# A change to a kernel

A Trainium2 kernel in raw Bass. Each change is traced through the code before it is run; then its result is given, and at the end why.

## The inputs

From the reference program:

~~~python
D_MODEL = 1024
BATCH = 1
SEQ = 256
DEPTH = 2
N_META = 16
EXPAND = 2
D_INNER = EXPAND * D_MODEL
BLOCK = 128
ROPE_THETA = 10000.0
EPS = 1e-6
NEG_INF = -1e30
MLA_HEADS = 8
MLA_Q_RANK = 384
MLA_KV_RANK = 256
MLA_NOPE = 128
MLA_ROPE = 64
MLA_QK = MLA_NOPE + MLA_ROPE
MLA_V = 128
MLA_WIDTH = MLA_HEADS * MLA_V
SWA_HEADS = 8
SWA_KV_HEADS = 2
SWA_REP = SWA_HEADS // SWA_KV_HEADS
SWA_HEAD_DIM = 128
SWA_WINDOW = 128
SWA_WIDTH = SWA_HEADS * SWA_HEAD_DIM
SWA_KV_WIDTH = SWA_KV_HEADS * SWA_HEAD_DIM
LRU_WIDTH = D_INNER
LRU_BLOCKS = 16
LRU_BLOCK_DIM = LRU_WIDTH // LRU_BLOCKS
LRU_C = 8.0
CONV_WIDTH = 4
CONV_PAD_LEFT = 2
CONV_PAD_RIGHT = 1
EVEN_SPLITS = (MLA_Q_RANK, MLA_KV_RANK, MLA_ROPE, SWA_WIDTH, SWA_KV_WIDTH, SWA_KV_WIDTH, D_INNER)
EVEN_IN = MLA_Q_RANK + MLA_KV_RANK + MLA_ROPE + SWA_WIDTH + 2 * SWA_KV_WIDTH + D_INNER
ODD_SPLITS = (LRU_WIDTH, D_INNER)
ODD_IN = LRU_WIDTH + D_INNER
N_EVEN = (DEPTH + 1) // 2
N_ODD = DEPTH // 2
CHUNK = 64
def setup_inputs(seed=0):
    out = dict(first_inputs(seed))
    for name, value in second_inputs(seed + 1).items():
        if name != "x":
            out[name + "_2"] = value
    return out
def setup_inputs(seed=0):
    import zlib
    import numpy as np
    out = dict(_drawn_inputs(seed))
    spreads = {}
    factors = {'norm_g': 7.154,
     'mla_g_q_lat': 8.0,
     'mla_g_kv_lat': 8.0,
     'mla_g_qn': 8.0,
     'mla_g_kn': 8.0,
     'swa_g_qn': 8.0,
     'swa_g_kn': 8.0,
     'swa_sink': 8.0,
     'lru_b_a': 64.0,
     'lru_b_x': 62.419,
     'lb_logits_2': 200.0,
     'hgrn_norm_2': 200.0,
     'lru_conv_b': 8.0,
     'ffn1_norm_2': 8.0,
     'ffn1_w_gate_2': 7.73,
     'ffn1_w_up_2': 7.203,
     'ffn1_w_down_2': 7.214,
     'mix_norm_2': 36.601,
     'pool_w_2': 5.001,
     'pool_scale_2': 51.553,
     'w_pool_proj_2': 4.983,
     'ffn2_norm_2': 8.0,
     'ffn2_w_gate_2': 7.696,
     'ffn2_w_up_2': 7.245,
     'ffn2_w_down_2': 7.247,
     'w_hgrn_proj_2': 3.05}
    for name, (base, spread) in spreads.items():
        noise = np.random.default_rng([zlib.crc32(name.encode()), seed]).standard_normal(out[name].shape)
        drawn = base * np.exp(spread * noise) if base else spread * noise
        out[name] = jnp.asarray(drawn.astype(out[name].dtype))
    for name, factor in factors.items():
        out[name] = (out[name] * factor).astype(out[name].dtype)
    return out
~~~

## The kernel

This version passes the check below. Parts that the changes do not touch are left out, as marked.

~~~python
from contextlib import ExitStack, contextmanager
import numpy as np
import concourse.bass as bass
from concourse import mybir
F32 = mybir.dt.float32
F32R = mybir.dt.float32r
U32 = mybir.dt.uint32
ALU = mybir.AluOpType
ACT = mybir.ActivationFunctionType
AX_X = mybir.AxisListType.X
P = 128
D = 1024
# ... lines 13 to 15 left out
T1 = N_META + SEQ
T2 = SEQ
EPS = 1e-6
LAYERS = 2
NEVER = -1e30
RING = 6
RAW = 3
LEAD = 4
# ... lines 24 to 96 left out
def odd_place(kind, n, q=0):
    banks = [t[0] for t in ODD_TILES]
    at = [t[1:] for t in ODD_TILES].index((kind, n, q))
    older = [i for i in range(at) if banks[i] == banks[at]]
    return banks[at], ODD_TILES[older[-1]][1:] if older else None
OUT_AFTER = {1: 0, 3: 1}
NH = 8
# ... lines 104 to 106 left out
C_N0, C_N1, C_CN, C_QN, C_QR, C_KN, C_KR, C_SQ, C_SK, C_SINK, C_CW, C_CB, C_BA, C_BX, C_LAM = (
# ... lines 108 to 112 left out
        self.turn, self.slot = turn, slot
# ... lines 114 to 118 left out
class Count:
    def __init__(self, eng, sem):
        self.eng, self.sem, self.base, self.k = eng, sem, 0, 0
    def up(self, ins):
        ins.then_inc(self.sem, 1)
        self.k += 1
# ... lines 125 to 138 left out
def program(nc, stream, x0, cols, rope, mats, band, levels, inv_count, out):
    slabs = stream.shape[0]
    ncols = cols.shape[1]
    with ExitStack() as ctx:
        def sb(name, shape, dt=F32):
            return ctx.enter_context(nc.sbuf_tensor(name, shape, dt))
        def sem(name):
            return ctx.enter_context(nc.semaphore(name))
        PS = ctx.enter_context(nc.psum_tensor("PS", [P, 8, 512], F32))
        raw = sb("raw", [P, RAW, SLAB])
        w_hi = sb("w_hi", [P, RING, SLAB], F32R)
        w_lo = sb("w_lo", [P, RING, SLAB], F32R)
        X = sb("X", [P, DC, T1])
        zf = sb("zf", [P, DC, T1])
        YH = sb("YH", [P, 16, T1], F32R)
        YL = sb("YL", [P, 16, T1], F32R)
        zH, zL = YH[:, 0:DC, :], YL[:, 0:DC, :]
        cH, cL = YH[:, DC:DC + 5, :], YL[:, DC:DC + 5, :]
        hH = sb("hH", [P, 2, T1], F32R)
        hL = sb("hL", [P, 2, T1], F32R)
        rsf = sb("rsf", [P, T1])
        ident = sb("ident", [P, P])
# ... lines 161 to 166 stand in the diff
        qscale = sb("qscale", [P, 2 * NH, 3])
        gain = sb("gain", [P, 1])
        fixed = sb("fixed", [P, 1])
        eps_col = fixed[:, 0:1]
        stat = sb("stat", [P, 2, 4, 3])
        nq, nsink = sb("nq", [P, NH, 3]), sb("nsink", [P, NH])
        sg, hf = zf[:, 0:2, 0:T2], zf[:, 2:4, 0:T2]
        work = sb("work", [P, 22464])
# ... lines 175 to 185 left out
        QN, QR, KN, KR = part(NH, T1), part(4, T1), part(NH, T1), part(NH, T1)
        halves = part(2)
        QS, KS, G = part(NH, T1), part(2, T1), part(16, T1)
        PE_, SQPE, PER = part(T1), part(T1), part(T1)
        VM, VS = part(3, 1024), part(3, 256)
        at_xg = taken[0]
        XG, RT = part(2, 2, T1), part(2, T1)
        TAB = part(4, T1)
# ... lines 194 to 199 stand in the diff
        SB = [zflat[:, b * 3 * (T1 + 1):(b + 1) * 3 * (T1 + 1)].rearrange("p (a k) -> p a k", a=3) for b in range(2)]
        PT = [XG[:, :, :, :].rearrange("p a b t -> p (a b) t")[:, 0:3, :], TAB[:, 0:3, :]]
        maskR, identR = [hH[:, 0, :], hH[:, 1, :], hL[:, 0, :]], hL[:, 1, 0:P]
        MASK = work[:, at_xg + 3 * T1:at_xg + 6 * T1].rearrange("p (a t) -> p a t", a=3)
        taken[0] = 0
# ... lines 205 to 212 left out
        fz, Ee, Lg, Mx, Kt, Qt, Pf, Sf = (part(HD) for _ in range(8))
# ... lines 214 to 227 left out
        cols_loaded, ident_loaded, c_loaded, x_ready = sem("cols_loaded"), sem("ident_loaded"), sem("c_loaded"), sem("x_ready")
        consts, warm_ready, zeroed = sem("consts"), sem("warm_ready"), sem("zeroed")
# ... lines 230 to 234 left out
        dve_step, act_step, pool_step = sem("dve_step"), sem("act_step"), sem("pool_step")
        lb_d, lb_a = sem("lb_d"), sem("lb_a")
        tile_out, v_out = sem("tile_out"), sem("v_out")
        c2_loaded, u2_clear = sem("c2_loaded"), sem("u2_clear")
        job_out, m_loaded = sem("job_out"), sem("m_loaded")
# ... lines 240 to 246 stand in the diff
        y_ready, yhi_ready, ylo_ready = sem("y_ready"), sem("yhi_ready"), sem("ylo_ready")
        sp_d, sp_a = sem("sp_d"), sem("sp_a")
        whole_landed, out_used = [sem(f"whole_landed{i}") for i in range(WHOLE)], sem("out_used")
        tap_done, xc_ready, lru_done, lru_out = sem("tap_done"), sem("xc_ready"), sem("lru_done"), sem("lru_out")
        gs_ready, gp_ready, li_ready, la_ready, tau_ready, sw_ready = sem("gs_ready"), sem("gp_ready"), sem("li_ready"), sem("la_ready"), sem("tau_ready"), sem("sw_ready")
# ... lines 252 to 281 left out
        def even(k):
            return Slab(0, 0).at(k)
# ... lines 284 to 288 left out
        def ring(kind, n):
            return odd(RING_ORDER.index((kind, n)))
        def odd_bank(kind, n, q=0):
            return odd_place(kind, n, q)[0]
# ... lines 293 to 314 stand in the diff
        def _(sp):
            for j in range(4):
                sp.dma_start(X[:, 2 * j:2 * j + 2, :], x0[:, 2 * j:2 * j + 2, :]).then_inc(x_loaded[j], 16)
            sp.dma_start(raw[:, 0, :], stream[0]).then_inc(landed[0], 16)
            sp.dma_start(C[:], cols).then_inc(cols_loaded, 16)
            for s in range(1, RAW):
                sp.dma_start(raw[:, s, :], stream[s]).then_inc(landed[s], 16)
            sp.dma_start(ident[:], mats[:, 2, :]).then_inc(ident_loaded, 16)
# ... lines 323 to 326 left out
            def load(n):
# ... lines 328 to 330 left out
                elif n < E_SLABS + O_RING:
# ... lines 332 to 335 left out
            def turns(a, b, behind):
                with sp.Fori(a, b) as turn:
                    for s in range(RAW):
                        sp.wait_ge(lo_ready, turn * RAW + s - RAW + 1)
                        sp.dma_start(raw[:, s, :], stream[turn * RAW + s + behind]).then_inc(landed[s], 16)
# ... lines 341 to 353 left out
        def _(pool):
            step = Count(pool, pool_step)
            pool.memset(ones[:], 1.0).then_inc(consts, 1)
            pool.memset(warm[:], 1.0).then_inc(warm_ready, 1)
            pool.memset(stat[:], 0.0).then_inc(consts, 1)
# ... lines 359 to 371 stand in the diff
                if i >= WHOLE:
                    kind, k = WHOLES[i - WHOLE]
                    if kind == "lru":
                        pool.wait_ge(lru_done, 8 * (k + 1))
# ... lines 376 to 381 left out
            step.up(pool.memset(wa[:], 0.0))
# ... lines 383 to 409 left out
        def _(act):
            step = Count(act, act_step)
            def split(s):
                act.wait_ge(landed[s.slot % RAW], (s.turn * (RING // RAW) + s.slot // RAW + 1) * 16)
                if not (isinstance(s.turn, int) and s.turn == 0):
                    act.wait_ge(w_used, s.n - RING + 1)
                act.activation(w_hi[:, s.slot, :], raw[:, s.slot % RAW, :], ACT.Copy).then_inc(hi_ready, 1)
            def norm(v, xr, T, xo):
                act.activation(warm[:, 1:2], warm[:, 0:1], ACT.Sqrt)
                for j in range(4):
# ... lines 420 to 423 left out
                    act.activation(zf[:, 2 * j:2 * j + 2, 0:T], X[:, 2 * j:2 * j + 2, xo:xo + T], ACT.Square).then_inc(sq_ready, 1)
# ... lines 425 to 427 left out
                act.activation(rsf[:, 0:T], PS[:, 6, 0:T], ACT.Sqrt, bias=eps_col, scale=1.0 / D).then_inc(root_ready, 1)
# ... lines 429 to 431 left out
            def norm_hi(v, T):
                for c in range(DC):
                    act.wait_ge(zf_ready, v * DC + c + 1)
                    act.activation(zH[:, c, 0:T], zf[:, c, 0:T], ACT.Copy).then_inc(zhi_ready, 1)
                    if v == 0 and c == 4:
                        split(Slab(0, FIRST))
            def enter(xr, col):
                def square(j):
                    act.wait_ge(x_ready, xr + j + 1)
                    act.activation(zf[:, 2 * j:2 * j + 2, 0:T2], X[:, 2 * j:2 * j + 2, XO:], ACT.Square).then_inc(xsq_ready, 1)
                def high(c):
                    act.wait_ge(x_ready, xr + c // 2 + 1)
                    act.activation(zH[:, c, 0:T2], X[:, c, XO:], ACT.Copy, scale=C[:, bass.ds(col + c, 1)]).then_inc(xhi_done, 1)
# ... lines 445 to 458 left out
            def ffn(base, f0, e):
                def turn(g, f, b, d):
                    split(g.at(LEAD))
                    if b == 0 and not d:
                        root(e)
                    split(g.at(LEAD + 1))
                    act.wait_ge(ga_ready, f + 1)
                    act.activation(sg[:, b, :], sg[:, b, :], ACT.Silu).then_inc(sg_ready, 1)
                    if d:
                        split(g.at(LEAD + 2))
                    act.wait_ge(hf_ready, f + 1)
                    act.activation(hH[:, b, 0:T2], hf[:, b, :], ACT.Copy).then_inc(hhi_ready, 1)
# ... lines 471 to 478 left out
            def mixer(lay, e):
                base = layer_slab(lay, K_MIX)
                def normed(c):
                    act.wait_ge(zf_ready, (lay + 2) * DC + c + 1)
                    act.activation(nH[:, c, 0:T2], zf[:, c, 0:T2], ACT.Copy).then_inc(zhi_ready, 1)
# ... lines 484 to 513 left out
                act.activation(Lg[:], Ee[:], ACT.Ln, bias=1.0).then_inc(fsig_ready, 1)
# ... lines 515 to 526 left out
                act.activation(Pf[:], Pf[:], ACT.Ln, bias=1.0).then_inc(mixf_ready, 1)
# ... lines 528 to 547 left out
                for j, m in enumerate(LEVELS):
# ... lines 549 to 552 left out
                    if j == 5:
                        act.wait_ge(d_ready, lay + 1)
                        act.activation(dH[:], wa[:, :, POOL_PAD:], ACT.Copy).then_inc(dhi_ready, 1)
                split(base.at(M_PW + LEAD))
                act.wait_ge(w_used, base.at(M_PW).n + 1)
                for g in range(4):
                    ps = lay * C_LAYER + C2 + C_PS + g
                    last = act.activation(pH[:, g, :], PS[:, 6 + g // 2, (g % 2) * T2:(g % 2 + 1) * T2], ACT.Copy,
                                          scale=C[:, ps:ps + 1])
# ... lines 562 to 564 left out
                act.activation(Lg[:], PS[:, 2:4, :], ACT.Square).then_inc(osq_ready, 1)
# ... lines 566 to 568 left out
                act.activation(rms[:], rms[:], ACT.Sqrt).then_inc(oroot_ready, 1)
# ... lines 570 to 572 left out
                act.activation(dH, zf[:, 4:8, 0:T2], ACT.Copy).then_inc(ghi_ready, 1)
                later(M_G + 15, False)
                for m in range(DC):
# ... lines 576 to 579 left out
                    act.activation(hH[:, m % 2, 0:T2], hf[:, m % 2, :], ACT.Copy).then_inc(mhi_ready, 1)
                split(base.at(mix_o(DC - 1) + LEAD))
            def job(s, jobs):
                split(s.at(LEAD))
                act.wait_ge(w_used, s.n + 1)
                for j, dst, rows, width in jobs:
# ... lines 586 to 615 stand in the diff
                        m1, m2 = m0 + half, m0 + 2 * half
# ... lines 617 to 626 stand in the diff
                act.wait_ge(job_out, 5)
                for c in range(5):
                    act.activation(csq[:, c, :], cf[:, c, :], ACT.Square).then_inc(csq_ready, 1)
                job(even(E_PE), [(5, PE_[:], P, T1)])
                act.wait_ge(css_done, 2)
                act.activation(RT[:, 0, :], PS[:, 0, 0:T1], ACT.Sqrt, bias=eps_col, scale=1.0 / 384)
                act.activation(RT[:, 1, :], PS[:, 1, 0:T1], ACT.Sqrt, bias=eps_col, scale=1.0 / 256).then_inc(croot_ready, 1)
                def units_at(p):
                    if p + 1 in UNIT_AT:
                        unit_squares(UNIT_AT.index(p + 1))
                    if p in UNIT_AT:
                        unit_root(UNIT_AT.index(p))
                def swa_query(i):
                    job(even(e_qs(i)), [(J_QS[i], QS[:, i, :], P, T1)])
                    units_at(e_qs(i))
                for i in range(2):
                    job(even(E_KS + i), [(J_KS + i, KS[:, i, :], P, T1)])
                    units_at(E_KS + i)
                for c in range(5):
                    act.wait_ge(cf_ready, c + 1)
                    act.activation(cH[:, c, :], cf[:, c, :], ACT.Copy).then_inc(chi_ready, 1)
# ... lines 648 to 661 left out
                act.wait_ge(qms_ready, 1)
                act.activation(qscale[:], qscale[:], ACT.Sqrt).then_inc(qroot_ready, 1)
                job(even(E_VS + 1), [(J_VS + t, VS[0:m, t, :], m, 256) for t, (_, m) in enumerate(ROWS)])
                act.preload_act_table_set("exp_and_others")
                def exps(n):
# ... lines 667 to 669 left out
                    for t, (_, m) in enumerate(ROWS):
                        act.wait_ge(nb_ready, 3 * n + t + 1)
                        act.activation(SB[b][0:m, t, 0:T1], PS[0:m, t, 0:T1], ACT.Exp, bias=stat[0:m, b, 1, t:t + 1],
                                       scale=qscale[0:m, n, t:t + 1], accum_out=stat[0:m, b, 2, t:t + 1]).then_inc(e_done, 1)
                    if kind:
                        act.activation(stat[0:96, b, 3, :], stat[0:96, b, 1, :], ACT.Exp,
                                       bias=C[0:96, C_SINK + n - NH:C_SINK + n - NH + 1]).then_inc(sink_done, 1)
                def gate(n):
                    act.wait_ge(w_used, even(E_G + n).n + 1)
                    act.activation(G[:, n, :], PS[:, 7, 0:T1], ACT.Tanh, scale=0.5).then_inc(ga_tanh, 1)
                def take_pt(n):
# ... lines 681 to 685 left out
                    act.activation(PT[b][0:80, 2, :], PS[0:80, 5, 0:T1], ACT.Copy).then_inc(pt_ready, 1)
                def high(n):
                    act.wait_ge(y_ready, n + 1)
                    if n == NH:
                        act.wait_ge(w_used, even(E_G + 15).n + 1)
                    act.activation(YH[:, y_slot(n), :], G[:, n, :], ACT.Copy).then_inc(yhi_ready, 1)
                for n in range(2 * NH):
                    split(even(E_G + n + LEAD))
                    exps(n)
                    if n == 3:
# ... lines 696 to 698 left out
                        act.activation(identR, ident[:], ACT.Copy).then_inc(mr_ready, 1)
# ... lines 700 to 703 left out
                for k in range(16):
# ... lines 705 to 707 left out
                    if k == 1:
                        act.wait_ge(sp_d, 1)
                        act.activation(sp[:, 1], sp[:, 0], ACT.Exp, scale=-1.0).then_inc(sp_a, 1)
# ... lines 711 to 716 left out
            def odd_layer():
                def tap(g, r, slab=True):
# ... lines 719 to 726 left out
                    act.activation(XC[:, g % 2, r, :], PS[:, odd_bank("u", n), 0:T1], ACT.Identity, scale=C[:, w:w + 1],
                                   bias=C[:, C_CB + n:C_CB + n + 1]).then_inc(tap_done, 1)
                def gates(g, r):
# ... lines 730 to 732 left out
                    for q in range(4):
                        act.wait_ge(lru_done, 4 * n + q + 1)
                        d = q // 2
                        bias = (C_BX if q % 2 else C_BA) + 16 * d + n
                        dst = (LI if q % 2 else LW)[:, g % 2, 2 * r + d, :]
                        act.activation(dst, PS[:, odd_bank("lru", n, q), 0:T1], ACT.Tanh, scale=0.5,
                                       bias=C[:, bias:bias + 1]).then_inc(lru_out, 1)
                def output_gate(g, r):
# ... lines 741 to 745 left out
                    act.activation(GS[:, r, :], PS[:, odd_bank("gate", n), 0:T2], ACT.Tanh, scale=0.5).then_inc(gs_ready, 1)
                def decay(g, r):
                    k = 4 * g + r
                    act.wait_ge(lru_out, 4 * k + 4)
                    for d in range(2):
                        n = 16 * d + k
                        last = act.activation(LA[:, g % 2, 2 * r + d, :], LW[:, g % 2, 2 * r + d, :], ACT.Exp, scale=sp[:, 1, n:n + 1],
                                              bias=sp[:, 1, n:n + 1])
# ... lines 754 to 762 left out
                def roots(g):
                    act.wait_ge(tau_ready, 4 * g + 4)
                    act.activation(LW[:, g % 2], LW[:, g % 2], ACT.Sqrt, scale=0.25).then_inc(sw_ready, 1)
                def last_root(r):
                    act.wait_ge(tau_ready, 4 * LAST + r + 1)
                    lw = LW[:, LAST % 2, 2 * r:2 * r + 2, :]
                    act.activation(lw, lw, ACT.Sqrt, scale=0.25).then_inc(sw_ready, 1)
# ... lines 770 to 817 left out
            for j in range(4):
                act.wait_ge(x_ready, LAYERS * 12 + XR2 - 4 + j + 1)
                act.activation(zf[:, 2 * j:2 * j + 2, 0:T2], X[:, 2 * j:2 * j + 2, XO:], ACT.Square).then_inc(xsq_ready, 1)
            act.wait_ge(xss_done, LAYERS * 3 + 1)
            act.activation(rsc, PS[:, 4, 0:2], ACT.Sqrt, bias=eps_col, scale=1.0 / D).then_inc(xroot_ready, 1)
        @block.vector
        def _(dve):
            step = Count(dve, dve_step)
            def split(s):
                dve.wait_ge(hi_ready, highs(s))
                dve.tensor_tensor(w_lo[:, s.slot, :], raw[:, s.slot % RAW, :], f32(w_hi[:, s.slot, :]),
                                  ALU.subtract).then_inc(lo_ready, 1)
# ... lines 830 to 890 left out
            def root(e, columns=False):
# ... lines 892 to 894 left out
                dve.reciprocal(rsb, rsb).then_inc(rsb_ready, 1)
                dve.wait_ge(rsb_ready, e + 1)
            def ffn(base, f0, e):
                def turn(g, f, b, d):
                    entry = b == 0 and not d
                    split(g.at(LEAD))
                    if entry:
                        root(e)
                    else:
                        split(g.at(LEAD + 1))
                    dve.wait_ge(w_used, g.n + 1)
                    dve.tensor_tensor(sg[:, b, :], PS[:, 4 + b, 0:T2], rsb, ALU.mult).then_inc(ga_ready, 1)
                    dve.wait_ge(w_used, g.n + 2)
                    dve.tensor_tensor(hf[:, b, :], PS[:, 6 + b, 0:T2], rsb, ALU.mult).then_inc(up_ready, 1)
                    dve.wait_ge(up_ready, f + 1)
                    dve.wait_ge(sg_ready, f + 1)
                    dve.tensor_tensor(hf[:, b, :], hf[:, b, :], sg[:, b, :], ALU.mult).then_inc(hf_ready, 1)
                    if d:
                        split(g.at(LEAD + 2))
                    dve.wait_ge(hhi_ready, f + 1)
                    dve.tensor_tensor(hL[:, b, 0:T2], hf[:, b, :], f32(hH[:, b, 0:T2]), ALU.subtract).then_inc(hlo_ready, 1)
                    if entry:
                        split(g.at(LEAD + 1))
# ... lines 918 to 925 left out
            def mixer(lay, e, col):
# ... lines 927 to 978 left out
                for j, m in enumerate(LEVELS):
# ... lines 980 to 991 left out
                    if j < 7:
                        dve.wait_ge(ps_ready, lay * 8 + j + 1)
                        sl, _ = tree(Sf, m)
# ... lines 995 to 997 left out
                        dve.tensor_tensor(pr, pr, pl[:, :, m - 1:m].to_broadcast([P, B, m]), ALU.add).then_inc(ps_ready, 1)
# ... lines 999 to 1018 left out
                dve.tensor_scalar(rms[:], PS[:, 0, 0:8], 4.0 / P, 4.0 * EPS, ALU.mult, ALU.add).then_inc(oms_ready, 1)
# ... lines 1020 to 1022 left out
                dve.tensor_tensor(Lg[:, :].rearrange("p (n t) -> p n t", t=P), ident[:, None, :].to_broadcast([P, 8, P]),
                                  rms[:, :, None].to_broadcast([P, 8, P]), ALU.mult).then_inc(odiag_ready, 1)
# ... lines 1025 to 1053 left out
            def middle_parts():
# ... lines 1055 to 1076 left out
                step.up(dve.tensor_scalar(lb[:, 5], lb[:, 4], 1e-18, None, ALU.max))
                dve.tensor_scalar(lb[:, 6], lb[:, 9], 1e-18, None, ALU.max).then_inc(lb_d, 1)
                step.up(dve.tensor_scalar(lb[:, 2], lb[:, 4], 0.0, NEVER, ALU.is_le, ALU.mult))
                step.step(dve.tensor_scalar(lb[:, 3], lb[:, 9], 0.0, NEVER, ALU.is_le, ALU.mult))
            def last_parts():
                dve.wait_ge(lb_a, 3)
                step.up(dve.tensor_tensor(lb[:, 7], lb[:, 7], lb[:, 2], ALU.add))
                step.step(dve.tensor_tensor(lb[:, 8], lb[:, 8], lb[:, 3], ALU.add))
                step.step(dve.tensor_tensor(lb[:, 10], lb[:, 8], lb[:, 7], ALU.subtract))
            def even_layer():
                def c_scale():
                    dve.wait_ge(croot_ready, 1)
                    step.step(dve.reciprocal(RT[:], RT[:]))
                    for c in range(5):
                        dve.scalar_tensor_tensor(cf[:, c, :], cf[:, c, :], C[:, C_CN + c:C_CN + c + 1], RT[:, c // 3, :],
                                                 ALU.mult, ALU.mult).then_inc(cf_ready, 1)
# ... lines 1093 to 1115 stand in the diff
                            step.up(dve.tensor_tensor(XG[:, v, 0, :], XG[:, v, 0, :], TAB[:, 0, :], ALU.mult))
# ... lines 1117 to 1137 stand in the diff
                        elif kind == "sq":
                            last = dve.tensor_tensor(QS[:, pair, :], ROT[v], XG[:, v], ALU.add)
                        else:
                            step.step(dve.tensor_tensor(ROT[v], ROT[v], XG[:, v], ALU.add))
                            last = dve.tensor_tensor(KS[:], ROT[v], UR, ALU.mult)
                    last.then_inc(uout_ready, 1)
                def finish_at(p):
                    if p - 1 in UNIT_AT:
                        finish(UNIT_AT.index(p - 1))
                for i in range(E_KS):
                    split(even(i + LEAD))
                step.up(dve.tensor_tensor(gain[:], C[:, C_QN:C_QN + 1], C[:, C_KN:C_KN + 1], ALU.mult))
                split(even(E_KS + LEAD))
                c_scale()
                dve.wait_ge(c_loaded, 16)
                for part_of, m0, m1 in ((3, 0, 64), (1, 0, 32), (1, 64, 96)):
                    step.up(dve.tensor_scalar(TAB[m0:m1, part_of, :], TAB[m0:m1, part_of, :], -1.0, None, ALU.mult))
                step.wait()
# ... lines 1156 to 1179 stand in the diff
                dve.wait_ge(qroot_ready, 1)
                step.step(dve.reciprocal(qscale[:], qscale[:]))
                step.up(dve.tensor_scalar(nsink[:], C[:, C_SINK:C_SINK + NH], -1.0, None, ALU.mult))
                step.up(dve.tensor_scalar(qscale[:, 0:NH], qscale[:, 0:NH], QK_SCALE[0], None, ALU.mult))
                step.step(dve.tensor_scalar(qscale[:, NH:], qscale[:, NH:], QK_SCALE[1], None, ALU.mult))
                step.step(dve.tensor_scalar(nq[:], qscale[:, NH:], -1.0, None, ALU.mult))
                def shift(n):
                    b, kind, h = n % 2, n // NH, n % NH
                    for t, (_, m) in enumerate(ROWS):
# ... lines 1189 to 1194 left out
                        else:
                            last = dve.scalar_tensor_tensor(stat[0:m, b, 1, t:t + 1], top, -1.0, qscale[0:m, n, t:t + 1], ALU.mult, ALU.mult)
# ... lines 1197 to 1208 left out
                def gate(n):
                    dve.wait_ge(ga_tanh, n + 1)
                    dve.scalar_tensor_tensor(G[:, n, :], G[:, n, :], 1.0, PS[:, 7, 0:T1], ALU.add, ALU.mult).then_inc(gate_ready, 1)
                def gated(n):
                    dve.wait_ge(pv_done, n + 1)
                    dve.wait_ge(gate_ready, n + 1)
                    dve.scalar_tensor_tensor(G[:, n, :], PS[:, 6, 0:T1], 0.5, G[:, n, :], ALU.mult, ALU.mult).then_inc(y_ready, 1)
                def low(n):
                    dve.wait_ge(yhi_ready, n + 1)
                    dve.tensor_tensor(YL[:, y_slot(n), :], G[:, n, :], f32(YH[:, y_slot(n), :]), ALU.subtract).then_inc(ylo_ready, 1)
# ... lines 1219 to 1238 left out
                for c in range(0, DC, 2):
                    if c < DC - 2:
                        dve.wait_ge(sums_ready, c // 2 + 1)
                    else:
                        dve.wait_ge(w_used, even(E_SLABS - 1).n + 1)
                    dve.tensor_tensor(X[:, c:c + 2, :], PS[:, c:c + 2, 0:T1], X[:, c:c + 2, :], ALU.add).then_inc(x_ready, 1)
            def odd_layer():
# ... lines 1246 to 1289 left out
                for n in range(STEPS):
                    g, r = n // 4, n % 4
                    inputs = [(m // 4, m % 4) for m in INPUTS_AT.get(n, ())]
                    turn = g and r == 0
# ... lines 1294 to 1313 left out
            dve.wait_ge(ident_loaded, 16)
# ... lines 1315 to 1328 left out
            dve.tensor_tensor(Lg[:, 0:T2].rearrange("p (n t) -> p n t", t=P), ident[:, None, :].to_broadcast([P, 2, P]),
                              rsc[:, :, None].to_broadcast([P, 2, P]), ALU.mult).then_inc(odiag_ready, 1)
# ... lines 1331 to 1336 left out
        def _(pe):
# ... lines 1338 to 1380 left out
            def job(j, rows=P, width=T1):
                if j >= 4:
                    pe.wait_ge(job_out, j - 3)
                return PS[0:rows, 4 + j % 4, 0:width]
            def rows3(to, x, k, m0, m, s, at, width, start, stop):
                xh, xl = x[0][:, k, m0:m0 + m], x[1][:, k, m0:m0 + m]
                wh, wl = w_hi[:, s.slot, at:at + width], w_lo[:, s.slot, at:at + width]
                pe.matmul(to, xh, wh, start=start, stop=False, skip_group_check=True)
                pe.matmul(to, xh, wl, start=False, stop=False, skip_group_check=True)
                return pe.matmul(to, xl, wh, start=False, stop=stop, skip_group_check=True)
            def even_layer():
                beside([even(i) for i in range(FIRST)], [job(i) for i in range(FIRST)], 0)
                for i in range(FIRST, 6):
                    from_z(even(i), job(i), T1)
                for c in range(5):
                    pe.wait_ge(csq_ready, c + 1)
                    last = pe.matmul(PS[:, c // 3, 0:T1], ones[:], csq[:, c, :], start=(c in (0, 3)), stop=(c in (2, 4)))
                    if c in (2, 4):
# ... lines 1399 to 1424 stand in the diff
                for i in range(2):
                    from_z(even(E_KS + i), job(J_KS + i), T1)
                    if i == 0:
                        pe.wait_ge(croot_ready, 1)
                    units_at(E_KS + i)
                def swa_query(i):
                    from_z(even(e_qs(i)), job(J_QS[i]), T1)
# ... lines 1432 to 1434 left out
                pe.wait_ge(clo_ready, 5)
                for i in range(2):
                    s = even(E_K + i)
                    pe.wait_ge(lo_ready, s.n + 1)
                    for a in range(4):
                        to = job(J_K + 4 * i + a)
# ... lines 1441 to 1446 left out
                for i in range(6):
                    s = even(E_Q + i)
                    pe.wait_ge(lo_ready, s.n + 1)
                    for a in range(2):
                        to = job(J_Q + 2 * i + a)
# ... lines 1452 to 1455 left out
                for i in range(2):
                    s = even(E_V + i)
                    pe.wait_ge(lo_ready, s.n + 1)
                    for t, (m0, m) in enumerate(ROWS):
                        to = job(J_V + 3 * i + t, m, 512)
                        for k in range(2):
                            last = rows3(to, (cH, cL), 3 + k, m0, m, s, k * 512, 512, k == 0, k == 1)
                    last.then_inc(w_used, 1)
                    units_at(E_V + i)
                for i in range(2):
                    s = even(E_VS + i)
                    pe.wait_ge(lo_ready, s.n + 1)
                    for t, (m0, m) in enumerate(ROWS):
                        to = job(J_VS + t, m, 256)
# ... lines 1470 to 1476 stand in the diff
                    if n == NH:
                        pe.wait_ge(mr_ready, 1)
                    for t, (m0, m) in enumerate(ROWS):
                        if n:
                            pe.wait_ge(e_done, 3 * (n - 1) + t + 1)
                        to = PS[0:m, t, 0:T1]
                        if kind == 0:
                            pe.matmul(to, QN[:, h, m0:m0 + m], KN[:, h, :], start=True, stop=False)
                            last = pe.matmul(to, QR[:, h // 2, m0:m0 + m], KR[:, h, :], start=False, stop=True)
                        else:
                            pe.matmul(to, QS[:, h, m0:m0 + m], KS[:, h // 4, :], start=True, stop=False)
                            last = pe.matmul(to, identR[:, 0:m], maskR[t], start=False, stop=True)
# ... lines 1489 to 1514 left out
                for k in range(16):
# ... lines 1516 to 1518 left out
                    for m in (0, 1, 2, 3, 4, 5, 7, 6) if k == 0 else range(DC):
                        if k == 0:
                            if m == 0:
                                pe.wait_ge(e_done, 3 * 2 * NH)
                            elif m == 3:
                                values(2 * NH - 1)
                            elif m == 7:
                                pe.wait_ge(gate_ready, 2 * NH)
                            elif m == 6:
                                pe.wait_ge(y_ready, 2 * NH)
# ... lines 1529 to 1532 left out
            def odd_layer():
                def tile(kind, n, q=0, width=T1):
                    bank, older = odd_place(kind, n, q)
# ... lines 1536 to 1580 left out
            def enter(base, e, banks, columns=False):
# ... lines 1582 to 1593 left out
                pe.matmul(PS[:, 0, 0:T2], ones[:], zf[:, 0, 0:T2], start=True, stop=True).then_inc(xss_done, 1)
# ... lines 1595 to 1618 left out
            def mixer(lay, e):
# ... lines 1620 to 1683 left out
                for h in range(HEADS):
                    to = PS[:, 2 + h // 2, (h % 2) * T2:(h % 2 + 1) * T2]
# ... lines 1686 to 1738 left out
            pe.matmul(PS[:, 5, 0:T2], ones[:], Lg[:, 0:T2], start=True, stop=True).then_inc(ospread_done, 1)
# ... lines 1740 to 1819 left out
def _constants():
# ... lines 1821 to 1835 left out
    bias = np.where(seen, 0.0, NEVER).astype(np.float32)
    band = np.zeros((P, 3, T1), np.float32)
    for t, (m0, m) in enumerate(ROWS):
# ... lines 1839 to 1868 left out
~~~

## The check

Each version is built for the chip and then run in the instruction-level simulator with its race detector on. The run must end, and the outputs must be finite and agree with the reference within bounds. A version can fail by a data race, a semaphore race, a deadlock, NaN or inf, wrong values, a read of memory that it has not written, or a refusal by the build. The simulator fills memory that was never written with NaN and refuses most reads of bytes that still belong to an earlier tile.

## Change 1, to the kernel above

~~~diff
--- before.py
+++ after.py
@@ -161,6 +161,7 @@
         C = sb("C", [P, ncols])
         ones = sb("ones", [P, P])
         warm = sb("warm", [P, 2])
+        pick = sb("pick", [P, 2 * NH - 1])
         lb = sb("lb", [P, 12, LAYERS, HEADS])
         sp = sb("sp", [P, 4, 32])
         rms = sb("rms", [P, 8])
@@ -194,6 +195,8 @@
         cf = G[:, 0:5, :]
         csq = zf
         usq = [zf[:, 3 * b:3 * b + 3, :] for b in range(2)]
+        ksq = [G[:, 0:4, :], G[:, 5:9, :]]
+        KROOT = rsf[0:NH, :]
         UR = zf[:, 6:8, :]
         ROT = [G[:, 12:14, :], G[:, 14:16, :]]
         zflat = zf[:, :, :].rearrange("p c t -> p (c t)")
@@ -240,7 +243,7 @@
         csq_ready, css_done, croot_ready = sem("csq_ready"), sem("css_done"), sem("croot_ready")
         cf_ready, chi_ready, clo_ready = sem("cf_ready"), sem("chi_ready"), sem("clo_ready")
         usq_ready, uss_done, ums_ready, uroot_ready, uout_ready = sem("usq_ready"), sem("uss_done"), sem("ums_ready"), sem("uroot_ready"), sem("uout_ready")
-        us_read, xg_ready, qms_ready, qroot_ready = sem("us_read"), sem("xg_ready"), sem("qms_ready"), sem("qroot_ready")
+        us_read, kroot_ready, kinv_ready, xg_ready, qms_ready, qroot_ready = sem("us_read"), sem("kroot_ready"), sem("kinv_ready"), sem("xg_ready"), sem("qms_ready"), sem("qroot_ready")
         swapped = [sem(f"swapped{b}") for b in range(2)]
         ga_tanh, gate_ready, mr_ready, sink_done, s_done, nb_ready, e_done, p_ready = sem("ga_tanh"), sem("gate_ready"), sem("mr_ready"), sem("sink_done"), sem("s_done"), sem("nb_ready"), sem("e_done"), sem("p_ready")
         t_done, pt_ready, pv_done = sem("t_done"), sem("pt_ready"), sem("pv_done")
@@ -293,22 +296,24 @@
         J_KS, J_K, J_Q, J_V, J_VS, J_END = 6, 12, 24, 36, 42, 45
         J_QS = (8, 9, 10, 11, 20, 21, 22, 23)
         EVEN_SOURCE = even_source()
-        UNITS = [("pe", 0), ("sk", 0), ("sq", 0), ("sq", 1), ("mk", 0), ("mk", 1), ("sq", 2), ("mk", 2), ("sq", 3)]
-        UNITS += [("mq", 0), ("mk", 3), ("mq", 1), ("mq", 2), ("mq", 3)]
-        UNIT_AT = (7, 9, 11, 13, 14, 16, 17, 18, 19, 21, 22, 23, 24, 25)
-        KEYS = ("sk", "mk")
+        UNITS = [("pe", 0), ("sk", 0), ("sq", 0), ("ks", 0), ("ks", 1), ("sq", 1), ("kb", 0), ("sq", 2), ("kb", 1), ("sq", 3)]
+        UNITS += [("kb", 2), ("mq", 0), ("kb", 3), ("mq", 1), ("mq", 2), ("mq", 3)]
+        UNIT_AT = (7, 9, 11, 13, 14, 15, 16, 17, 18, 19, 20, 21, 22, 23, 24, 25)
+        TURNING, QUERIES = ("pe", "sk", "sq", "mq"), ("sq", "mq")
         def y_slot(n):
             return (n + NH) % (2 * NH)
+        def count(kinds, i):
+            return sum(kind in kinds for kind, _ in UNITS[:i])
+        def sums_before(i):
+            return i - count(("pe",), i)
+        def outs_before(i):
+            return i - count(("ks",), i)
         def turns_before(i):
-            return sum(kind != "mk" for kind, _ in UNITS[:i])
+            return count(TURNING, i)
         def turn(i):
             return turns_before(i) % 2
-        def roots_before(i):
-            return sum(kind in KEYS for kind, _ in UNITS[:i])
-        def reads_before(i):
-            return sum(kind not in KEYS for kind, _ in UNITS[:i])
         def swaps_up_to(i):
-            return sum({"mk": 0, "pe": 4, "mq": 4, "sk": 2, "sq": 2}[kind]
+            return sum({"ks": 0, "kb": 0, "pe": 4, "mq": 4, "sk": 2, "sq": 2}[kind]
                        for k, (kind, _) in enumerate(UNITS[:i + 1]) if turn(k) == turn(i))
         block = ctx.enter_context(nc.Block())
         @block.sync
@@ -359,13 +364,15 @@
             pool.memset(qscale[:], 1.0).then_inc(consts, 1)
             pool.memset(halves, 0.0).then_inc(zeroed, 1)
             pool.memset(KR, 0.0).then_inc(zeroed, 1)
-            pool.wait_ge(zeroed, 2)
+            pool.memset(pick[:], 0.0).then_inc(zeroed, 1)
+            pool.wait_ge(zeroed, 3)
             for a in range(2):
                 pool.memset(halves[64 * a:64 * a + 64, a:a + 1], 1.0).then_inc(zeroed, 1)
-            pool.memset(SQPE[64:128], 0.0).then_inc(zeroed, 1)
             pool.wait_ge(zeroed, 5)
+            pool.memset(pick[:, NH - 1:NH], 1.0).then_inc(zeroed, 1)
+            pool.wait_ge(zeroed, 6)
             pool.memset(fixed[:, 0:1], EPS).then_inc(consts, 1)
-            pool.wait_ge(uout_ready, len(UNITS))
+            pool.wait_ge(uout_ready, outs_before(len(UNITS)))
             pool.dma_start(MASK, band).then_inc(m_loaded, 16)
             pool.wait_ge(x_ready, 4)
             for i in range(WHOLE_SLABS):
@@ -586,30 +593,35 @@
                     act.activation(dst, PS[0:rows, 4 + j % 4, 0:width], ACT.Copy).then_inc(job_out, 1)
             def unit_squares(i):
                 kind, j = UNITS[i]
-                b, pair = i % 2, slice(2 * j, 2 * j + 2)
-                act.wait_ge(job_out, {"pe": 6, "sk": J_KS + 2, "sq": J_QS[2 * j + 1] + 1, "mk": J_K + 2 * j + 2, "mq": J_Q + 2 * j + 6}[kind])
-                if i >= 2:
-                    act.wait_ge(uss_done, i - 1)
-                older = [k for k in range(i) if UNITS[k][0] != "mk"][-2:]
+                v, pair = turn(i), slice(2 * j, 2 * j + 2)
+                older = [k for k in range(i) if UNITS[k][0] in TURNING][-2:]
                 if kind == "pe":
+                    act.wait_ge(job_out, 6)
                     act.activation(SQPE[0:64], PE_[0:64], ACT.Square).then_inc(usq_ready, 1)
-                    act.activation(XG[:, turn(i), 0, :], PE_[:], ACT.Copy, scale=C[:, C_KR:C_KR + 1]).then_inc(xg_ready, 1)
-                elif kind == "mk":
-                    act.activation(usq[b][:, 0:2, :], KN[:, pair, :], ACT.Square).then_inc(usq_ready, 1)
+                    act.activation(XG[:, v, 0, :], PE_[:], ACT.Copy, scale=C[:, C_KR:C_KR + 1]).then_inc(xg_ready, 1)
+                elif kind == "ks":
+                    act.wait_ge(job_out, J_K + 4 * j + 4)
+                    act.wait_ge(clo_ready, 5)
+                    act.activation(ksq[j][:, 0:2, :], KN[:, 4 * j:4 * j + 2, :], ACT.Square)
+                    act.activation(ksq[j][:, 2:4, :], KN[:, 4 * j + 2:4 * j + 4, :], ACT.Square).then_inc(usq_ready, 1)
                 elif kind == "mq":
-                    act.activation(usq[b][:, 0:2, :], QN[:, pair, :], ACT.Square)
-                    act.activation(usq[b][:, 2, :], QR[:, j, :], ACT.Square).then_inc(usq_ready, 1)
-                    act.wait_ge(uout_ready, older[0] + 1)
-                    act.activation(XG[:, turn(i), 0, :], QR[:, j, :], ACT.Copy, scale=C[:, C_QR:C_QR + 1]).then_inc(xg_ready, 1)
-                else:
+                    act.wait_ge(job_out, J_Q + 2 * j + 6)
+                    act.wait_ge(uss_done, sums_before(older[0] + 1))
+                    act.activation(usq[v][:, 0:2, :], QN[:, pair, :], ACT.Square)
+                    act.activation(usq[v][:, 2, :], QR[:, j, :], ACT.Square).then_inc(usq_ready, 1)
+                    act.wait_ge(uout_ready, outs_before(older[0] + 1))
+                    act.activation(XG[:, v, 0, :], QR[:, j, :], ACT.Copy, scale=C[:, C_QR:C_QR + 1]).then_inc(xg_ready, 1)
+                elif kind != "kb":
+                    act.wait_ge(job_out, J_KS + 2 if kind == "sk" else J_QS[2 * j + 1] + 1)
                     src, g = (KS[:, 0:2, :], C_SK) if kind == "sk" else (QS[:, pair, :], C_SQ)
-                    act.activation(usq[b][:, 0:2, :], src, ACT.Square).then_inc(usq_ready, 1)
+                    if len(older) == 2 and UNITS[older[0]][0] != "pe":
+                        act.wait_ge(uss_done, sums_before(older[0] + 1))
+                    act.activation(usq[v][:, 0:2, :], src, ACT.Square).then_inc(usq_ready, 1)
                     if len(older) == 2:
-                        act.wait_ge(uout_ready, older[0] + 1)
-                    act.activation(XG[:, turn(i), :, :], src, ACT.Copy, scale=C[:, g:g + 1]).then_inc(xg_ready, 1)
-                if kind != "mk":
+                        act.wait_ge(uout_ready, outs_before(older[0] + 1))
+                    act.activation(XG[:, v, :, :], src, ACT.Copy, scale=C[:, g:g + 1]).then_inc(xg_ready, 1)
+                if kind in TURNING:
                     act.wait_ge(xg_ready, turns_before(i) + 1)
-                    v = turn(i)
                     half = 32 if kind in ("pe", "mq") else 64
                     heads_in = slice(0, 1) if half == 32 else slice(0, 2)
                     for m0 in range(0, P, 2 * half):
@@ -617,10 +629,12 @@
                         act.dma_start(ROT[v][m0:m1, heads_in, :], XG[m1:m2, v, heads_in, :]).then_inc(swapped[v], 16)
                         act.dma_start(ROT[v][m1:m2, heads_in, :], XG[m0:m1, v, heads_in, :]).then_inc(swapped[v], 16)
             def unit_root(i):
-                if UNITS[i][0] in KEYS:
-                    k = roots_before(i)
-                    act.wait_ge(ums_ready, k + 1)
+                if UNITS[i][0] == "sk":
+                    act.wait_ge(ums_ready, 1)
                     act.activation(UR, RT[:], ACT.Sqrt).then_inc(uroot_ready, 1)
+                elif UNITS[i] == ("ks", 1):
+                    act.wait_ge(uss_done, sums_before(i + 1))
+                    act.activation(KROOT, PS[0:NH, 0, 0:T1], ACT.Sqrt, bias=eps_col[0:NH], scale=1.0 / 192).then_inc(kroot_ready, 1)
             def even_layer():
                 for i in range(5):
                     job(even(i), [(i, cf[:, i, :], P, T1)])
@@ -1093,23 +1107,18 @@
                 def unit(i):
                     kind, j = UNITS[i]
                     v = turn(i)
-                    dve.wait_ge(uss_done, i + 1)
-                    a0 = 2 * (i % 2)
-                    if kind in KEYS:
-                        if kind == "mk":
-                            dve.scalar_tensor_tensor(RT[:], PS[:, a0:a0 + 2, 0:T1], 1.0 / 192, SQPE[:, None, :].to_broadcast([P, 2, T1]),
-                                                     ALU.mult, ALU.add).then_inc(ums_ready, 1)
-                        else:
-                            dve.wait_ge(cf_ready, 5)
-                            dve.tensor_scalar(RT[:], PS[:, a0:a0 + 2, 0:T1], 1.0 / 128, EPS, ALU.mult, ALU.add).then_inc(ums_ready, 1)
-                    elif kind == "pe":
-                        dve.tensor_scalar(SQPE[:], PS[:, a0, 0:T1], 1.0 / 192, EPS, ALU.mult, ALU.add).then_inc(us_read, 1)
-                        dve.wait_ge(us_read, 1)
-                    else:
+                    if kind == "sk":
+                        dve.wait_ge(uss_done, sums_before(i + 1))
+                        dve.wait_ge(cf_ready, 5)
+                        dve.tensor_scalar(RT[:], PS[:, 2:4, 0:T1], 1.0 / 128, EPS, ALU.mult, ALU.add).then_inc(ums_ready, 1)
+                    elif kind in QUERIES:
+                        dve.wait_ge(uss_done, sums_before(i + 1))
                         n = 2 * j if kind == "mq" else NH + 2 * j
-                        dve.tensor_copy(qscale[0:96, n:n + 2, 0:2], PS[0:96, a0:a0 + 2, 0:2])
-                        dve.tensor_copy(qscale[0:80, n:n + 2, 2:3], PS[0:80, a0:a0 + 2, 2:3]).then_inc(us_read, 1)
-                    if kind != "mk":
+                        at = 6 * (count(QUERIES, i) % 2)
+                        sums = PS[:, 1, at:at + 6].rearrange("p (a t) -> p a t", a=2)
+                        dve.tensor_copy(qscale[0:96, n:n + 2, 0:2], sums[0:96, :, 0:2])
+                        dve.tensor_copy(qscale[0:80, n:n + 2, 2:3], sums[0:80, :, 2:3]).then_inc(us_read, 1)
+                    if kind in TURNING:
                         dve.wait_ge(swapped[v], 16 * swaps_up_to(i))
                         if kind in ("pe", "mq"):
                             step.up(dve.tensor_tensor(ROT[v][:, 0, :], ROT[v][:, 0, :], TAB[:, 1, :], ALU.mult))
@@ -1117,21 +1126,25 @@
                         else:
                             step.up(dve.tensor_tensor(ROT[v], ROT[v], TAB[:, 3:4, :].to_broadcast([P, 2, T1]), ALU.mult))
                             step.up(dve.tensor_tensor(XG[:, v], XG[:, v], TAB[:, 2:3, :].to_broadcast([P, 2, T1]), ALU.mult))
-                def invert(i, a):
-                    dve.wait_ge(uroot_ready, roots_before(i) + 1)
-                    step.up(dve.reciprocal(UR[:, a, :], UR[:, a, :]))
-                def finish(i, inverted=False):
+                def finish(i):
                     kind, j = UNITS[i]
                     v, pair = turn(i), slice(2 * j, 2 * j + 2)
-                    if kind in KEYS and not inverted:
-                        invert(i, 0)
-                        invert(i, 1)
-                    if kind == "mk":
+                    if kind == "ks":
+                        if j == 1:
+                            dve.wait_ge(kroot_ready, 1)
+                            dve.reciprocal(KROOT, KROOT).then_inc(kinv_ready, 1)
+                        return
+                    if kind == "kb":
                         step.wait()
-                        dve.scalar_tensor_tensor(KN[:, pair, :], KN[:, pair, :], gain[:], UR, ALU.mult, ALU.mult)
-                        dve.tensor_tensor(KR[0:64, 2 * j, :], PER[0:64, :], UR[0:64, 0, :], ALU.mult)
-                        last = dve.tensor_tensor(KR[64:128, 2 * j + 1, :], PER[64:128, :], UR[64:128, 1, :], ALU.mult)
+                        dve.wait_ge(uss_done, sums_before(i + 1))
+                        dve.wait_ge(uout_ready, 1)
+                        dve.scalar_tensor_tensor(KN[:, pair, :], KN[:, pair, :], gain[:], PS[:, 2:4, 0:T1], ALU.mult, ALU.mult)
+                        dve.tensor_tensor(KR[0:64, 2 * j, :], PER[0:64, :], PS[0:64, 2, 0:T1], ALU.mult)
+                        last = dve.tensor_tensor(KR[64:128, 2 * j + 1, :], PER[64:128, :], PS[64:128, 3, 0:T1], ALU.mult)
                     else:
+                        if kind == "sk":
+                            dve.wait_ge(uroot_ready, 1)
+                            step.up(dve.reciprocal(UR, UR))
                         step.wait()
                         if kind in ("pe", "mq"):
                             last = dve.tensor_tensor(PER[:] if kind == "pe" else QR[:, j, :], ROT[v][:, 0, :], XG[:, v, 0, :], ALU.add)
@@ -1156,24 +1169,17 @@
                 dve.wait_ge(consts, 4)
                 for p in range(E_KS + 1, E_VS):
                     i = UNIT_AT.index(p) if p in UNIT_AT else None
-                    if i and p - 1 in UNIT_AT and UNITS[i - 1][0] == "mk":
-                        invert(i - 1, 0)
+                    finish_at(p)
+                    split(even(p + LEAD))
+                    if i is not None:
                         unit(i)
-                        invert(i - 1, 1)
-                        finish(i - 1, True)
-                        split(even(p + LEAD))
-                    else:
-                        finish_at(p)
-                        split(even(p + LEAD))
-                        if i is not None:
-                            unit(i)
                     if p == E_KS + 2:
                         for c in range(5):
                             dve.wait_ge(chi_ready, c + 1)
                             dve.tensor_tensor(cL[:, c, :], cf[:, c, :], f32(cH[:, c, :]), ALU.subtract).then_inc(clo_ready, 1)
                 finish_at(E_VS)
                 split(even(E_VS + LEAD))
-                dve.wait_ge(uout_ready, len(UNITS))
+                dve.wait_ge(uout_ready, outs_before(len(UNITS)))
                 step.up(dve.tensor_scalar(qscale[:, 0:NH], qscale[:, 0:NH], 1.0 / 192, EPS, ALU.mult, ALU.add))
                 dve.tensor_scalar(qscale[:, NH:], qscale[:, NH:], 1.0 / 128, EPS, ALU.mult, ALU.add).then_inc(qms_ready, 1)
                 split(even(E_VS + 1 + LEAD))
@@ -1399,26 +1405,43 @@
                         last.then_inc(css_done, 1)
                 def unit(i):
                     kind, j = UNITS[i]
-                    b = i % 2
-                    a0 = 2 * b
-                    if i >= 2 and UNITS[i - 2][0] in KEYS:
-                        pe.wait_ge(ums_ready, roots_before(i - 1))
-                    elif i >= 2:
-                        pe.wait_ge(us_read, reads_before(i - 1))
-                    pe.wait_ge(usq_ready, i + 1)
-                    if kind in ("mq", "sq"):
+                    v = turn(i)
+                    if kind in QUERIES:
+                        k = count(QUERIES, i)
+                        if k >= 2:
+                            pe.wait_ge(us_read, k - 1)
+                        pe.wait_ge(usq_ready, i + 1 - count(("kb",), i))
                         for a in range(2):
                             for t, (m0, m) in enumerate(ROWS):
-                                to = PS[0:m, a0 + a, t:t + 1]
-                                last = pe.matmul(to, usq[b][:, a, m0:m0 + m], ones[:, 0:1], start=True, stop=(kind == "sq"))
+                                at = 6 * (k % 2) + 3 * a + t
+                                to = PS[0:m, 1, at:at + 1]
+                                last = pe.matmul(to, usq[v][:, a, m0:m0 + m], ones[:, 0:1], start=True, stop=(kind == "sq"))
                                 if kind == "mq":
-                                    last = pe.matmul(to, usq[b][:, 2, m0:m0 + m], halves[:, a:a + 1], start=False, stop=True)
-                    elif kind in KEYS:
+                                    last = pe.matmul(to, usq[v][:, 2, m0:m0 + m], halves[:, a:a + 1], start=False, stop=True)
+                        last.then_inc(uss_done, 1)
+                    elif kind == "sk":
+                        pe.wait_ge(usq_ready, i + 1)
                         for a in range(2):
-                            last = pe.matmul(PS[:, a0 + a, 0:T1], ones[:], usq[b][:, a, :], start=True, stop=True)
-                    else:
-                        last = pe.matmul(PS[:, a0, 0:T1], ones[:], SQPE[:], start=True, stop=True)
-                    last.then_inc(uss_done, 1)
+                            last = pe.matmul(PS[:, 2 + a, 0:T1], ones[:], usq[v][:, a, :], start=True, stop=True)
+                        last.then_inc(uss_done, 1)
+                    elif kind == "ks":
+                        pe.wait_ge(usq_ready, i + 1)
+                        to = PS[0:NH, 0, 0:T1]
+                        if j == 0:
+                            pe.matmul(to, ones[0:64, 0:NH], SQPE[0:64, :], start=True, stop=False)
+                        for a in range(4):
+                            h = 4 * j + a
+                            last = pe.matmul(to, pick[:, NH - 1 - h:2 * NH - 1 - h], ksq[j][:, a, :], start=False, stop=(h == NH - 1))
+                        last.then_inc(uss_done, 1)
+                    elif kind == "kb":
+                        pe.wait_ge(ident_loaded, 16)
+                        pe.wait_ge(kinv_ready, 1)
+                        if j:
+                            pe.wait_ge(uout_ready, outs_before(UNITS.index(("kb", j - 1)) + 1))
+                        for a in range(2):
+                            h = 2 * j + a
+                            last = pe.matmul(PS[:, 2 + a, 0:T1], ident[0:NH, h:h + 1].to_broadcast([NH, P]), KROOT, start=True, stop=True)
+                        last.then_inc(uss_done, 1)
                 def units_at(p):
                     if p in UNIT_AT:
                         unit(UNIT_AT.index(p))
@@ -1470,7 +1493,7 @@
                         for c in range(4):
                             last = rows3(to, (zH, zL), 4 * i + c, m0, m, s, c * 256, 256, i == 0 and c == 0, i == 1 and c == 3)
                     last.then_inc(w_used, 1)
-                pe.wait_ge(uout_ready, len(UNITS))
+                pe.wait_ge(uout_ready, outs_before(len(UNITS)))
                 pe.wait_ge(job_out, J_END)
                 def scores(n):
                     kind, h = n // NH, n % NH
~~~

### Trace

1. Hunks in order.
- `pick` [P, 15] is added in SBUF, 60 bytes per partition.
- `ksq` aliases G[0:4] and G[5:9]; `KROOT` aliases rsf[0:8].
- Semaphores `kroot_ready` and `kinv_ready` are added.
- UNITS grows to 16 entries, with new count helpers.
- Pool: `pick` memsets replace the SQPE[64:128] memset; `zeroed` reaches 6.
- ACT: squares go to `usq[v]` or `ksq[j]`; a root is taken into KROOT from bank 0.
- DVE: `unit` reads bank 1 columns for queries and banks 2-3 for sk; `finish` inverts KROOT and reads banks 2-3 for kb; `invert` is gone.
- PE: query sums go to bank 1 columns 0:6 or 6:12, ks to bank 0, sk and kb to banks 2-3.
- The final waits use outs_before(16).

2. Tables. Units: 0 pe, 1 sk, 2 sq0, 3 ks0, 4 ks1, 5 sq1, 6 kb0, 7 sq2, 8 kb1, 9 sq3, 10 kb2, 11 mq0, 12 kb3, 13 mq1, 14 mq2, 15 mq3. UNIT_AT holds 16 positions: 7, 9, 11, then 13 to 25. Turning units alternate v: pe 0, sk 1, sq0 0, sq1 1, sq2 0, sq3 1, mq0 0, mq1 1, mq2 0, mq3 1. There are 14 outs and 15 sums.

3. Does `pick` pick the right row? Only column 7 is 1. Head h takes columns 7-h to 15-h, so local column h is 1: head 0 uses 7:15, head 7 uses 0:8. Row h of PS[0:8, 0] gets the squares of head h, and `ones[0:64, 0:NH]` adds the rope squares to all eight rows with start=True. Sqrt with scale 1/192 and bias EPS matches the removed sum/192 + SQPE. The values agree.

4. Is `pick` written before its first read? Pool waits `zeroed` 3 before the halves, 5 before the one, and 6 before `fixed`, whose memset is the fourth `consts` increment. DVE has `dve.wait_ge(consts, 4)` before the loop that raises `clo_ready`; ACT waits `clo_ready` 5 before the ks squares, and PE waits for their `usq_ready`. That chain covers it. SQPE rows 64:128 are unwritten, but the only remaining read is SQPE[0:64].

5. Does ksq[0] destroy cf? cf is G[0:5]. Its last readers are the ACT high copy and the DVE subtraction that increments `clo_ready`; ACT waits for 5. G[5:9] avoids cf and ROT at G[12:16]. Later G writes follow the PE work that waits `outs_before(16)` = 14. These aliases are ordered. KROOT overwrites rsf, whose norm readers finished before `zf_ready` reached 8, which ACT waited for.

6. Counts of `usq_ready`: pe 1, sk 2, sq0 3, ks0 4, ks1 5, sq1 6, sq2 7. PE waits 4 for ks0 (i=3), 5 for ks1, 6 for sq1, 8-1=7 for sq2, and 16-4=12 for mq3, the last. All match. DVE waits sums_before(3)=2 for sq0 and 15 for mq3, also right.

7. Deadlock? At ACT position 14 the sq1 squares come first, then the ks1 root waits for the PE sum at position 14. DVE at position 15 waits `kroot_ready`, having already split slab 18. PE kb0 at 16 waits `kinv_ready`; its slab was split by DVE at 12. kb1 at 18 waits for 5 outs (pe, sk, sq0, sq1, kb0), and the kb0 finish at DVE position 17 needs only the PE sum at 16. kb3 at 22 waits for the kb2 out at DVE 21. ACT job waits: ks0 needs job_out 16 and position 12 supplies it; mq3 needs 36, reached before it. No cycle appears.

8. Banks 2-3: DVE reads the sk sums at position 9, and kb0 follows `kinv_ready`, a later DVE instruction. Each next kb waits the previous kb's `uout_ready`, placed on its last reader. Bank 0: the croot Sqrt is waited for through `croot_ready` before ks0. Those banks close. The ks group stays open from 13 to 14, but only banks 4-7 are written between.

9. Operand legality: kb has a stationary [8,128] broadcast of one identity column and moving [8,272], giving row h on 128 partitions. The DVE kb instructions take one PSUM tensor each. Partition starts are 0 and 64. No refusal appears.

10. Bank 1 is different. Before, query units alternated bank pairs 0-1 and 2-3. Now `at = 6 * (k % 2) + 3 * a + t` and `to = PS[0:m, 1, at:at + 1]` keep every query in bank 1. The PE guard is `if k >= 2: pe.wait_ge(us_read, k - 1)`. That proves query k-2 has been read and says nothing of k-1. The bytes are disjoint, but the Trainium skill's PSUM page says a TensorE write and a VectorE read of one bank and quadrant at once collide even at disjoint columns, and that the guard must be by bank. Does another wait order the read of k-1 before the write of k?

11. First trip: sq0 (k=0) is read by DVE at position 11, after `split(even(15))`. PE writes sq1 at position 15, having waited for slab 15 in `lo_ready`, whose increment precedes that read. ACT's sq1 squares depend on `uout_ready` 1 and `clo_ready` 5, both earlier on DVE. Slab 18's load needs only slab 15's `lo_ready`. None covers the read.

12. Middle trip: sq2 (k=2, PE 17) waits `us_read` 1. kb0's wait for `kinv_ready` reaches the start of DVE position 15; sq1 is read after that and after the split of slab 19. Not covered. For mq1 (PE 23), kb3 waits for kb2's out, issued at DVE 21 before mq0 is read there. Not covered.

13. Last trips: mq2 (k=6, PE 24) waits `us_read` 5, while mq1 is read sixth, at DVE 23 behind the split of slab 27. mq3 (k=7, PE 25) waits 6 while mq2 is the seventh read, at DVE 24. ACT increments `usq_ready` before its wait on `uout_ready`, so that path does not help. `low` slab 25 was split at DVE 21. Both accesses touch bank 1, quadrants 0 to 2. The printed lines leave them unordered.

14. Is data lost if the two do not overlap? A start=True clears only the bank's written-bits, and every mq column completes its two matmuls in succession, so values stay right. The fault is solely the missing order.

15. Weighing: arithmetic, counts, first writes and waits hold. The one fault is the unordered DVE read and PE write in bank 1, first possible between sq0's read and sq1's sums and closest at mq1/mq2. A slab of matmuls usually separates them, so a detector that looks only at bytes or actual overlap would let it through. One that orders accesses by bank would report it. The forecast is a bank conflict, with real doubt.

Verdict before the run: it fails with a data race (chance of passing: 46 in 100).

### Result

The version failed with a data race.

~~~text
PsumBankConflict: PSUM bank conflict (core 0): PE WRITE(PS) and the earlier DVE READ(PS) both use PSUM bank 1, partitions 0-31, and nothing orders them: the earlier instruction is DVE instruction #63 and engine PE is only synchronized with DVE instructions through #61.
Prior Instruction I-2886 : DVE TensorCopy out=[dt.float32@qscale_set+26:[[48, 80], [3, 2]]] in=[dt.float32@PS_set+514:[[4096, 80], [3, 2]]]  update:S[us_read]++1
Current Instruction I-5823 :  PE Matmult wait:S[usq_ready]>=6 out=[dt.float32@PS_set+518:[[4096, 96], [1, 1]]] in=[dt.float32@ones_set:[[128, 128], [1, 1]], dt.float32@zf_set+816:[[2176, 128], [1, 96]]] start_tensor_calc=True stop_tensor_calc=True tile_size=(128, 128) tile_position=(0, 0) 
~~~

## Trying a fix

Step 10 found it. PE's sq1 sum, waiting `usq_ready` 6, writes bank 1 at 518, column 6. DVE instruction #63, sq0's copy from 514, column 2, is unordered: PE knows DVE only through #61. The guard must count the read of query k-1, not k-2.

~~~diff
--- before.py
+++ after.py
@@ -1409,6 +1409,6 @@
                     if kind in QUERIES:
                         k = count(QUERIES, i)
-                        if k >= 2:
-                            pe.wait_ge(us_read, k - 1)
+                        if k:
+                            pe.wait_ge(us_read, k)
                         pe.wait_ge(usq_ready, i + 1 - count(("kb",), i))
                         for a in range(2):
~~~

Query k now starts after all k earlier reads, so every DVE read of bank 1 precedes the next PE write there. The risk is a cycle. The tightest waits, mq2 at 24 and mq3 at 25, need DVE reads at 23 and 24, behind splits of slabs 27 and 28; ACT splits those before its waits on `w_used` 24 and 25, which PE raises before the units. No cycle appears. A second, hidden fault remains the main doubt. Chance of passing: 82 in 100.

The patched version passed the check.

The pass confirms that waiting for `us_read` k orders the bank 1 accesses and closes no cycle in the simulator; the patched version was not run on a chip. It cures the fault and keeps the change's bank layout. PE can no longer form query k's sums before DVE has read query k-1's, so alternating between columns 0:6 and 6:12 is no longer needed to keep them apart. Separate banks for alternate queries would be another mend, if the other accesses to the second bank were ordered with theirs. The try's argument about positions 23 to 25 rests partly on left-out lines, those that place ACT's jobs there; the pass agrees with it.

## Why change 1 failed

The rule that decides the case is in the Trainium skill's page "PSUM — Partial Sum Buffer": guard PSUM by bank and quadrant, not by address. Before the change, `a0 = 2 * (i % 2)` gave neighbouring units different banks, and the wait for unit i-2's read covered each reuse. On a chip, overlapping accesses of this kind raise an error and can give the reader wrong data, if timing makes them meet.

The trace in hindsight. Steps 10 and 11 decided it, and both name the missing order that the patched version supplies.

Step 10 is false in "query units alternated bank pairs 0-1 and 2-3": units alternated by index. sq2 (old index 6) and sq3 (8) both used banks 0-1, and mq0 (9) and mq1 (11) both used 2-3.

The first result settles step 15's doubt: the detector orders accesses by bank, even for disjoint columns. The later pairs of steps 12 and 13 follow from the code but are not in the message; the one wait now covers them as well.

Step 5's claim about rsf readers and step 7's "position 12 supplies it" rest partly on left-out lines. The patched version's pass agrees with them in the simulator.

To carry over. When small sums of successive units are packed into one PSUM bank, check that each TensorE write is ordered, by its own wait or through a chain of others, after the previous unit's VectorE read wherever the two share a quadrant, and not only after the read of the unit that last used the same columns.
